# A change to a kernel

A Trainium2 kernel in Tile. Each change is traced through the code before it is run; then its result is given, and at the end why.

## The inputs

From the reference program:

~~~python
D_MODEL = 2048
BATCH = 1
SEQ = 512
DEPTH = 1
CHUNK = 64
PLE_DIM = 256
DN_HEADS = 16
DN_HEAD_DIM = 128
DN_WIDTH = DN_HEADS * DN_HEAD_DIM
SHORT_CONV = 4
CONV_CH = D_MODEL
CONV_KERNEL = 31
N_BRANCHES = 2
EPS = 1e-6
IN_SIZES = (3 * DN_WIDTH,
            DN_WIDTH,
            DN_HEADS,
            DN_HEADS,
            2 * CONV_CH,
            CONV_CH,
            N_BRANCHES * D_MODEL)
IN_COLS = sum(IN_SIZES)
kernel_name = "hybrid_gdn_conformer_streaming_block"
_drawn_inputs = setup_inputs
def setup_inputs(seed: int = 0) -> dict:
    key = jax.random.key(seed)
    ks = jax.random.split(key, 24)
    f32 = jnp.float32
    nrm = lambda k, shape, s: jax.random.normal(k, shape, f32) * s
    gain = lambda k, shape: 1.0 + 0.05 * jax.random.normal(k, shape, f32)
    dt = jnp.exp(jax.random.uniform(ks[7], (DEPTH, DN_HEADS), f32, np.log(1e-3), np.log(1e-1)))
    return {
        "x": nrm(ks[0], (BATCH, SEQ, D_MODEL), 1.0),
        "p": nrm(ks[1], (DEPTH, BATCH, SEQ, PLE_DIM), 1.0),
        "g_pre": gain(ks[2], (DEPTH, D_MODEL)),
        "w_in": nrm(ks[3], (DEPTH, D_MODEL, IN_COLS), D_MODEL ** -0.5),
        "b_gate": nrm(ks[4], (DEPTH, N_BRANCHES * D_MODEL), 0.02),
        "w_conv_qkv": nrm(ks[5], (DEPTH, SHORT_CONV, 3 * DN_WIDTH), SHORT_CONV ** -0.5),
        "a_log": jnp.log(jax.random.uniform(ks[6], (DEPTH, DN_HEADS), f32, 1.0, 16.0)),
        "dt_bias": dt + jnp.log(-jnp.expm1(-dt)),
        "g_dn_out": gain(ks[8], (DEPTH, DN_HEAD_DIM)),
        "w_dw": nrm(ks[9], (DEPTH, CONV_KERNEL, CONV_CH), CONV_KERNEL ** -0.5),
        "b_dw": nrm(ks[10], (DEPTH, CONV_CH), 0.02),
        "ln_g": gain(ks[11], (DEPTH, CONV_CH)),
        "ln_b": nrm(ks[12], (DEPTH, CONV_CH), 0.02),
        "w_br_a": nrm(ks[13], (DEPTH, DN_WIDTH, D_MODEL), DN_WIDTH ** -0.5),
        "w_br_b": nrm(ks[14], (DEPTH, CONV_CH, D_MODEL), CONV_CH ** -0.5),
        "w_out": nrm(ks[15], (DEPTH, D_MODEL, D_MODEL), D_MODEL ** -0.5),
        "g_post": gain(ks[16], (DEPTH, D_MODEL)),
        "w_ple_gate": nrm(ks[17], (DEPTH, D_MODEL, D_MODEL), D_MODEL ** -0.5),
        "w_ple_proj": nrm(ks[18], (DEPTH, PLE_DIM, D_MODEL), PLE_DIM ** -0.5),
        "g_ple": gain(ks[19], (DEPTH, D_MODEL)),
    }
def setup_inputs(seed=0):
    import zlib
    import numpy as np
    out = dict(_drawn_inputs(seed))
    spreads = {}
    factors = {'b_gate': 8.0, 'b_dw': 4.292, 'ln_g': 3.024, 'ln_b': 8.0}
    for name, (base, spread) in spreads.items():
        noise = np.random.default_rng([zlib.crc32(name.encode()), seed]).standard_normal(out[name].shape)
        drawn = base * np.exp(spread * noise) if base else spread * noise
        out[name] = __import__('jax').numpy.asarray(drawn.astype(out[name].dtype))
    for name, factor in factors.items():
        out[name] = (out[name] * factor).astype(out[name].dtype)
    return out
~~~

## The kernel

This version passes the check below. Parts that the changes do not touch are left out, as marked.

~~~python
from collections import deque
from contextlib import ExitStack
import numpy as np
import concourse.bass as bass
import concourse.tile as tile
from concourse import mybir
F32 = mybir.dt.float32
F32R = mybir.dt.float32r
AF = mybir.ActivationFunctionType
ALU = mybir.AluOpType
AX = mybir.AxisListType.X
P = 128
T = 512
NTT = T // P
D = 2048
NK = D // P
NH = 16
CHUNK = 64
EPS = 1e-6
PLE = 256
# ... lines 21 to 38 stand in the diff
V_ALOG = V_GDN + 1
V_DT = V_ALOG + NH
V_COLS = V_DT + NH
C_ID = 0
C_SWAP = 128
C_CUM = 256
# ... lines 45 to 70 left out
def _body(ctx, tc, A, out):
    nc = tc.nc
    PSUM = bass.MemoryType.PSUM
    mm = nc.tensor.matmul
    const = ctx.enter_context(tc.tile_pool(name="const", bufs=1, side="right"))
    rawp = ctx.enter_context(tc.tile_pool(name="rawp", bufs=3, side="right"))
    ring = ctx.enter_context(tc.tile_pool(name="ring", bufs=4))
    hpool = ctx.enter_context(tc.tile_pool(name="hpool", bufs=32))
    slots = ctx.enter_context(tc.tile_pool(name="slots", bufs=21, side="right"))
    small = ctx.enter_context(tc.tile_pool(name="small", bufs=2, side="right"))
    dram = ctx.enter_context(tc.tile_pool(name="dram", bufs=1, space=bass.MemoryType.DRAM))
# ... lines 82 to 84 left out
    ident = cst[:, C_ID:C_ID + P]
    half_c = const.tile([P, 8], F32, name="half_c")
    nc.gpsimd.memset(half_c, 0.5)
    mhalf_c = const.tile([P, 8], F32, name="mhalf_c")
    nc.gpsimd.memset(mhalf_c, -0.5)
    pin = tc.keep_in_program_order
    def cc(col, n=P):
        return cst[:, col:col + n]
    def vv(col, n=1):
# ... lines 94 to 99 stand in the diff
        src = prep_src.popleft()
        raw = rawp.tile([P, 1024], F32, tag="raw", name="raw", bufs=3)
        nc.sync.dma_start(raw, src)
        for q in range(2):
            rq = raw[:, q * T:(q + 1) * T]
# ... lines 105 to 111 stand in the diff
    def next_piece():
        while len(prepped) < 3 and prep_src:
            prep()
        return prepped.popleft()
    jobs = deque()
    active = []
    def spawn(gen, period, key=None):
        active.append([gen, period, period, key])
    def tick():
        for a in list(active):
            a[2] -= 1
            if a[2] <= 0:
                steps = next(a[0], "end")
                if steps == "end":
                    active.remove(a)
                else:
                    a[2] = steps or a[1]
    def finish(key=None):
        while any(key is None or a[3] == key for a in active):
            for a in list(active):
                if (key is None or a[3] == key) and next(a[0], "end") == "end":
                    active.remove(a)
    def run_jobs():
        while jobs:
            jobs.popleft()()
    gps = ctx.enter_context(tc.tile_pool(name="gps", bufs=2, space=PSUM, side="right"))
    def w_in_tile(t):
        return A["w_in"][t]
# ... lines 140 to 159 left out
    hT = []
# ... lines 161 to 173 left out
        ps = [xps.tile([P, T], F32, tag="xp", name="e_ps") for _ in range(NTT)]
# ... lines 175 to 182 left out
        for tt in range(NTT):
# ... lines 184 to 187 left out
    def load_x():
        with tc.tile_pool(name="xin", bufs=1) as xin, tc.tile_pool(name="xps", bufs=6, space=PSUM) as xps:
# ... lines 190 to 219 left out
            for k in range(NK):
                ps = xps.tile([P, T], F32, tag="xp", name="xp")
                for tt in range(NTT):
                    nc.tensor.transpose(ps[:, tt * P:(tt + 1) * P], xs[tt][:, k * P:(k + 1) * P], ident)
                hh = hpool.tile([P, T], F32R, tag="h", name="hh")
                hl = hpool.tile([P, T], F32R, tag="h", name="hl")
                nc.scalar.activation(hh, ps, AF.Copy, scale=vv(V_GPRE + k))
# ... lines 227 to 247 stand in the diff
    OPND = {"P1": "A11", "Q5": "S1", "P7": "S3", "P6": "S2", "P3": "S4", "P2": "A12", "Q4": "A22"}
    def stepper(gen, n=1):
        def f(k=None):
            for _ in range(n):
                next(gen, None)
        return f
    def z_phase():
        ctx_z = ExitStack()
        zs = ctx_z.enter_context(tc.tile_pool(name="zs", bufs=32))
        zps = ctx_z.enter_context(tc.tile_pool(name="zps", bufs=6, space=PSUM))
        S = {n: [None] * 4 for n in ("S1", "S2", "S3", "S4")}
        def tt_(dst, a, b, op):
            nc.vector.tensor_tensor(dst, a, b, op)
        def split_s(name, k2, src):
            hi = zs.tile([P, T], F32R, tag="S", name="zoh", bufs=32)
            nc.scalar.copy(hi, src)
            lo = zs.tile([P, T], F32R, tag="S", name="zol", bufs=32)
            tt_(lo, src, hi.bitcast(F32), ALU.subtract)
            S[name][k2] = (hi, lo)
        def form():
            for k2 in range(4):
# ... lines 269 to 273 left out
                s1 = slots.tile([P, T], F32, tag="s", name="zsf")
                s3_ = slots.tile([P, T], F32, tag="s", name="zsf")
# ... lines 276 to 288 left out
                for kk, c in both:
                    tt_(s1[:, c], s1[:, c], hf[kk + 8][:, LO], ALU.add)
                split_s("S4", k2, s1)
                yield
        def opnd(name, kk, t):
            if name in S:
                c = (kk % 2) * 256 + t * P
# ... lines 296 to 342 stand in the diff
                while len(sources) < 4 and entries:
                    enter()
                src = sources.popleft()
                cnt["piece"] += 1
                if cnt["piece"] % 3:
                    w = ring.tile([P, 1024], F32R, tag="w", name="w")
                    hi, lo = w[:, 0:T], w[:, T:]
                else:
                    hi, lo = [slots.tile([P, T], F32R, tag="s", name="zw") for _ in range(2)]
# ... lines 352 to 355 left out
        def run(products, side=None):
            ps = {pr: [zps.tile([P, T], F32, tag="z", name="zp") for _ in range(2)] for pr in products}
            for q in range(4):
                for pr in products:
                    for n in range(2):
                        wh, wl = piece()
                        for t in range(2):
                            lh, ll = opnd(OPND[pr], 2 * q + n, t)
                            mm(ps[pr][t], lh, wh, start=q + n == 0, stop=False)
                            mm(ps[pr][t], ll, wh, start=False, stop=False)
                            mm(ps[pr][t], lh, wl, start=False, stop=q == 3 and n == 1)
                    if side:
                        side()
# ... lines 369 to 394 stand in the diff
            for t in range(2):
                tt_(u2[t], ps["P6"][t], s1[t], ALU.add)
                tt_(d[t], s5[t], u2[t], ALU.subtract)
# ... lines 398 to 412 stand in the diff
    z_phase()
    def ba_job():
        ps = gps.tile([P, T], F32, tag="g", name="g")
        for qt in range(4):
            hi, lo = next_piece()
            both = hi_lo[id(hi)]
# ... lines 419 to 432 left out
    heads_ctx = ExitStack()
    hd = heads_ctx.enter_context(tc.tile_pool(name="hd", bufs=2))
    wps = heads_ctx.enter_context(tc.tile_pool(name="wps", bufs=2, space=PSUM))
    sps = heads_ctx.enter_context(tc.tile_pool(name="sps", bufs=4, space=PSUM))
    hp1 = heads_ctx.enter_context(tc.tile_pool(name="hp1", bufs=1))
# ... lines 438 to 460 left out
        for tt in range(NTT):
# ... lines 462 to 530 left out
        blk = hp1.tile([P, P], F32R, name="blk")
# ... lines 532 to 550 left out
            ed = hd.tile([P, 2, NTT, 64], F32, tag="W", name="E_mk", bufs=1)
# ... lines 552 to 561 left out
    o_a = [None] * NH
# ... lines 563 to 565 left out
        nc.scalar.activation(y, ps, AF.Copy, scale=vv(w0 + 3))
# ... lines 567 to 570 left out
    def evac_k(h):
        def f(ps):
            y = conv4(ps, 16 + h)
            kc = hd.tile([P, T], F32, tag="kc", name="kc", bufs=2)
            nc.scalar.activation(kc, y, AF.Silu)
            kq = hd.tile([P, NTT, 4, 64], F32, tag="kq", name="kq", bufs=4)
            nc.gpsimd.tensor_copy(kq[:, :, 0::3, :], kc.rearrange("p (t x i) -> p t x i", x=2, i=64))
            hstate[h].update(kc=kc, kq=kq)
        return f
    def evac_q(h):
        def f(ps):
            y = conv4(ps, h)
            nc.scalar.activation(hstate[h]["kq"][:, :, 1:3, :], y.rearrange("p (t x i) -> p t x i", x=2, i=64), AF.Silu)
        return f
    def evac_v(h):
        def f(ps):
            y = conv4(ps, 32 + h)
            vc = hd.tile([P, T], F32, tag="vc", name="vc", bufs=2)
            nc.scalar.activation(vc, y, AF.Silu)
            hstate[h].update(vc=vc)
        return f
    def head_scan(g, hh, G):
# ... lines 593 to 599 left out
        S = None
        for c in range(8):
# ... lines 602 to 617 left out
            if c < 7:
# ... lines 619 to 627 left out
                S = S2
# ... lines 629 to 635 left out
        for tt in range(NTT):
# ... lines 637 to 644 left out
        for tt in range(NTT):
# ... lines 646 to 649 left out
        for tt in range(NTT):
            nc.tensor.transpose(po[:, tt].rearrange("p x i -> p (x i)"), O[:, tt, :], ident)
        yield
        oa = slots.tile([P, T], F32, tag="s", name="oa")
# ... lines 654 to 656 left out
        o_a[h] = oa
    def group(g):
# ... lines 659 to 662 left out
        sq = hd.tile([P, 8], F32, tag="sq", name="sq")
        nk = hd.tile([P, 8], F32, tag="nk", name="nk")
        c_all = hd.tile([P, 8], F32, tag="c_all", name="c_all")
        W = hd.tile([P, 8, 2, 64], F32, tag="W", name="W", bufs=1)
        Ec = E.rearrange("p h t i -> p (h t) i")
        junk = hd.tile([P, P], F32, tag="junk", name="junk", bufs=1)
        heads = []
# ... lines 670 to 672 left out
        for hh, h, s4, kq, kc, vc in heads:
# ... lines 674 to 688 left out
        for hh, h, s4, kq, kc, vc in heads:
# ... lines 690 to 696 left out
        for hh, h, s4, kq, kc, vc in heads:
# ... lines 698 to 706 left out
        for hh, h, s4, kq, kc, vc in heads:
# ... lines 708 to 715 left out
        for hh, h, s4, kq, kc, vc in heads:
# ... lines 717 to 764 left out
        py = wps.tile([P, 8, 32], F32, tag="w", name="py")
# ... lines 766 to 791 left out
        while scans:
            wait = None
            for s in list(scans):
                got = next(s, "end")
                if got == "end":
                    scans.remove(s)
# ... lines 798 to 819 stand in the diff
            nc.scalar.activation(sg, ps, AF.Sigmoid)
            sg_t[i] = sg
        return f
    def dwconv(i, u):
        w0 = V_DW + i * TAPS
        y = cpool[0].tile([P, T], F32, tag=cpool[1], name="uc")
        nc.scalar.activation(y, u, AF.Identity, scale=vv(w0 + TAPS - 1), bias=vv(V_BDW + i))
        yield
        for s in range(1, TAPS):
            nc.vector.scalar_tensor_tensor(y[:, s:], u[:, 0:T - s], vv(w0 + TAPS - 1 - s), y[:, s:], ALU.mult, ALU.add)
            yield
        if i == 0:
            acc.append(slots.tile([P, T], F32, tag="s", name="acc"))
            nc.gpsimd.tensor_copy(acc[0], y)
        else:
# ... lines 835 to 877 stand in the diff
    def presum():
        for jp in range(2):
            for q in range(4):
                cs = [slice(n * T, n * T + T) for n in range(2)]
                a = [slots.tile([P, T], F32, tag="s", name="wsum") for n in range(2)]
# ... lines 883 to 895 left out
                yield from give(a, T1)
                yield from give(b, T3)
                yield from take(a, B22, True)
                yield 24
                yield from give(a, T2)
# ... lines 901 to 969 stand in the diff
            nc.scalar.activation(u, u, AF.Silu, scale=vv(V_LNG + i), bias=vv(V_LNB + i))
            yield
            if i + 3 < NK:
                load_zb(i + 3)
            nc.vector.tensor_tensor(u, u, zb[i], ALU.mult)
            uh = low(0, "uh")
            nc.scalar.copy(uh, u)
            ul = low(LOP if i < 33 - LOP else 0, "ul")
            nc.vector.tensor_tensor(ul, u, uh.bitcast(F32), ALU.subtract)
# ... lines 979 to 999 stand in the diff
    def sw_split(pool, tag, src):
        hi = pool.tile([P, T], F32R, tag=tag, name="oph")
        nc.scalar.copy(hi, src)
# ... lines 1003 to 1065 stand in the diff
    s3 = ctx.enter_context(tc.tile_pool(name="s3", bufs=20))
    fps = ctx.enter_context(tc.tile_pool(name="fps", bufs=6, space=PSUM))
    fsm = ctx.enter_context(tc.tile_pool(name="fsm", bufs=1))
    LOW, HIGH, ALL = (0, 1), (2, 3), (0, 1, 2, 3)
    SLOT, HP_, S3_ = (slots, "s"), (hpool, "h"), (s3, "s3")
    def unit(home, name, dt=F32):
        return home[0].tile([P, T], dt, tag=home[1], name=name)
    def bcast_row(src, j, home=S3_):
# ... lines 1074 to 1084 left out
    WHICH = {"P1": (WO, B11), "P2": (WO, B21), "P3": (WO, B22),
             "Q5": (sums, T1), "P6": (sums, T2), "P7": (sums, T3), "Q4": (sums, T4)}
    entries = deque()
# ... lines 1088 to 1091 left out
    def load(jp, pr, q):
        n = loads[0]
        loads[0] += 1
        if n < 3 or n % 8 in (1, 4, 7):
            raw = rawp.tile([P, 1024], F32, tag="raw", name="raw", bufs=3)
        else:
            raw = s3.tile([P, 1024], F32, tag="rw", name="rw", bufs=5)
        src, blk = WHICH[pr]
        nc.sync.dma_start(raw, src[jp, blk, q])
        sources.append(raw)
    def split_piece():
        src = sources.popleft()
        n = count[0]
        count[0] += 1
        two = []
# ... lines 1107 to 1114 left out
        hi, lo = two
# ... lines 1116 to 1127 left out
        wh, wl = piece
# ... lines 1129 to 1140 left out
        return gps.tile([P, T], F32, tag="g", name="f")
    def run(products, side=None):
        ps = {}
        for q in range(4):
            for pr in products:
                piece = next_piece_sw()
                if q == 0:
                    ps[pr] = [bank() for _ in range(2)]
                for t in range(2):
                    mms(ps[pr][t], pr, piece, q, t)
                if side:
                    side()
        return ps
    def snap(home, ps):
        t = unit(home, "snap")
        nc.scalar.copy(t, ps)
        return t
    def add(dst, a, b):
        nc.vector.tensor_tensor(dst, a, b, ALU.add)
        return dst
    def minus(dst, a, b):
        nc.vector.tensor_tensor(dst, a, b, ALU.subtract)
        return dst
# ... lines 1164 to 1170 left out
        def f(tt, n, c):
            j = 2 * jp + n
            junk = unit(S3_, "fjunk")
            nc.scalar.activation(junk, c, AF.Square, accum_out=ssm[:, tt, j:j + 1])
            nc.vector.tensor_tensor(c, c, gp[n], ALU.mult)
            x1[tt][j] = c
# ... lines 1177 to 1193 left out
    def post(tts, xr):
        rm = inv_rms(ssm[:, tts[0]:tts[0] + 2, :], f"m{tts[0]}")
        for j in range(4):
# ... lines 1197 to 1199 left out
            for k2 in (2 * j, 2 * j + 1):
# ... lines 1201 to 1204 left out
                xh = unit(HP_, "xh", F32R)
                nc.scalar.copy(xh, ps)
                xl = unit(HP_, "xl", F32R)
                nc.vector.tensor_tensor(xl, ps, xh.bitcast(F32), ALU.subtract)
                x1T[k2, tts[0] // 2] = (xh, xl)
                yield
# ... lines 1211 to 1227 stand in the diff
    ps = run(("Q5",))
    s5 = [snap(S3_, x) for x in ps["Q5"]]
# ... lines 1230 to 1247 stand in the diff
    s5 = [snap(SLOT, x) for x in ps["Q5"]]
    xr = load_x_again(LOW, HP_)
    ps = run(("P6",))
    u2 = [add(unit(SLOT, "u2"), ps["P6"][t], s1[t]) for t in range(2)]
    d = [minus(unit(SLOT, "d"), s5[t], u2[t]) for t in range(2)]
    ps = run(("P3",))
    for t in range(2):
# ... lines 1255 to 1261 stand in the diff
    for t in range(2):
        fin(2 + t, 1, minus(s5[t], s5[t], u3[t]))
    xr = load_x_again(HIGH, SLOT)
    prep_src.extend(A["w_ple_gate"][j, kp] for j in (0, 0, 1, 2) for kp in range(8))
    ps = run(("Q4",), stepper(pgen, 3))
    drain(pgen)
    for t in range(2):
        fin(2 + t, 0, add(u3[t], ps["Q4"][t], u3[t]))
    def gemm_tm(lhs, evac, tts=ALL, side=None):
        ps = {tt: bank() for tt in tts}
        for k in range(NK):
            wh, wl = next_piece()
            if side:
                side(k)
            for tt in tts:
                lh, ll = lhs(k, tt)
# ... lines 1278 to 1280 left out
        for tt in tts:
# ... lines 1282 to 1284 left out
        for tt in range(NTT):
            e_t4[tt][j] = unit(S3_ if j < 2 else SLOT, "e")
            nc.sync.dma_start(e_t4[tt][j], pe_dram[j, tt])
    held = []
# ... lines 1289 to 1291 left out
            hold_raw[0] = rawp.tile([P, 1024], F32, tag="raw", name="raw", bufs=3)
            nc.sync.dma_start(hold_raw[0], A["w_ple_gate"][3, k // 2])
        rq = hold_raw[0][:, (k % 2) * T:(k % 2 + 1) * T]
        if k < 14:
            pool, tag, bufs = (s3, "rw", 5) if k < 5 else (s3, "wx", 5) if k < 10 else (ring, "w", 4)
            w = pool.tile([P, 1024], F32R, tag=tag, name="wh", bufs=bufs)
# ... lines 1298 to 1305 left out
        def f(tt, ps):
            e = e_t4[tt][3]
            sg = slots.tile([P, T], F32, tag="s", name="fsg")
            for h in range(2):
                c = slice(h * 256, h * 256 + 256)
                nc.scalar.activation(sg[:, c], ps[:, c], AF.Sigmoid)
                nc.vector.tensor_tensor(e[:, c], sg[:, c], e[:, c], ALU.mult)
                junk = slots.tile([P, T], F32, tag="s", name="fjunk")
                nc.scalar.activation(junk[:, c], e[:, c], AF.Square, accum_out=ssp[:, tt, 3 + h:4 + h])
            nc.vector.tensor_tensor(sg, e, gp, ALU.mult)
            e_t4[tt][3] = sg
        return f
    def ple_evac(j, gp):
        def f(tt, ps):
            sg = slots.tile([P, T], F32, tag="s", name="fsg")
            nc.scalar.activation(sg, ps, AF.Sigmoid)
            s = e_t4[tt][j]
            nc.vector.tensor_tensor(s, sg, s, ALU.mult)
            junk = slots.tile([P, T], F32, tag="s", name="fjunk")
            nc.scalar.activation(junk, s, AF.Square, accum_out=ssp[:, tt, j:j + 1])
            nc.vector.tensor_tensor(s, s, gp, ALU.mult)
# ... lines 1327 to 1331 left out
    for _ in pgen:
# ... lines 1333 to 1342 left out
    for tt in range(NTT):
        ps = bank()
# ... lines 1345 to 1356 left out
def _cm_tiles(w, cols):
    t = np.stack([w[:, c:c + P] for c in cols])
    return np.ascontiguousarray(t.reshape(len(cols), 2, 8, P, P).transpose(0, 1, 3, 2, 4).reshape(len(cols), 2, P, 8 * P))
def _tm_tiles(w):
    k = w.shape[0] // (2 * P)
    return np.ascontiguousarray(w.reshape(k, 2, P, 4, T).transpose(3, 0, 2, 1, 4).reshape(4, k, P, 2 * T))
def _sw_tiles(w):
    t = w.reshape(2, 4, 2, P, 2, 2, T).transpose(4, 0, 5, 1, 3, 2, 6)
    t = np.stack([t[:, 0, 0], t[:, 0, 1], t[:, 1, 1], t[:, 1, 0]], axis=1)
    return np.ascontiguousarray(t.reshape(2, 4, 4, P, 2 * T))
def _cols(v):
    return v.reshape(-1, P).T
def kernel(**inputs):
    import concourse.bacc as _bacc
# ... lines 1371 to 1381 stand in the diff
        "x": np.ascontiguousarray(a["x"]),
        "pT": np.ascontiguousarray(a["p"][0].T.reshape(2, P, T)),
        "vecs": np.ascontiguousarray(vecs),
# ... lines 1385 to 1392 stand in the diff
        "g_post": np.ascontiguousarray(a["g_post"].reshape(1, D)),
        "g_ple": np.ascontiguousarray(a["g_ple"].reshape(1, D)),
    }
    nc = _bacc.Bacc("TRN2", target_bir_lowering=False, num_devices=1, dynamic_dma_scratch_size=1024)
    feed, aps = {}, {}
# ... lines 1398 to 1407 left out
~~~

## The check

Each version is built for the chip and then run in the instruction-level simulator with its race detector on. The run must end, and the outputs must be finite and agree with the reference within bounds. A version can fail by a data race, a semaphore race, a deadlock, NaN or inf, wrong values, a read of memory that it has not written, or a refusal by the build. The simulator fills memory that was never written with NaN and refuses most reads of bytes that still belong to an earlier tile. Tile gives a tile its slot at its first write; tiles of one tag take their slots in the order in which the code first writes them, while other ready work may be reordered; a deadlock over slots is found when the kernel is built.

## Change 1, to the kernel above

~~~diff
--- before.py
+++ after.py
@@ -21,18 +21,16 @@
 TAPS = 31
 LOP = 23
 HP = 4
-CP = 6
+CP = 4
 QKV_TILES = 48
 Z_TILE0 = 48
 BA_TILE = 64
 GLU_TILE0 = 65
 ZB_TILE0 = 97
-GATE_TILE0 = 113
 V_GPRE = 0
 V_CONV = V_GPRE + NK
 V_DW = V_CONV + QKV_TILES * 4
-V_BG = V_DW + NK * TAPS
-V_BDW = V_BG + 32
+V_BDW = V_DW + NK * TAPS
 V_LNG = V_BDW + NK
 V_LNB = V_LNG + NK
 V_GDN = V_LNB + NK
@@ -94,6 +92,7 @@
         return vec[:, col:col + n]
     prep_src = deque()
     prepped = deque()
+    low_part = [nc.vector]
     def prep():
         if not prep_src:
             return
@@ -105,7 +104,7 @@
             w = ring.tile([P, 1024], F32R, tag="w", name="w")
             hi, lo = w[:, 0:T], w[:, T:]
             nc.scalar.copy(hi, rq)
-            nc.vector.tensor_tensor(lo, rq, hi.bitcast(F32), ALU.subtract)
+            low_part[0].tensor_tensor(lo, rq, hi.bitcast(F32), ALU.subtract)
             hi_lo[id(hi)] = w.rearrange("p (s c) -> p s c", s=2)
             prepped.append((hi, lo))
     hi_lo = {}
@@ -227,21 +226,15 @@
                 nc.vector.scalar_tensor_tensor(hl, ps, vv(V_GPRE + k), hh.bitcast(F32), ALU.mult, ALU.subtract)
                 hT.append((hh, hl))
     z_dram = dram.tile([NH, P, NTT, P], F32, name="z_dram")
-    g_dram = dram.tile([2 * NK, P, T], F32, name="g_dram")
+    g_dram = dram.tile([2, NTT, 4, P, T], F32, name="g_dram")
     zb_dram = dram.tile([NK, P, T], F32, name="zb_dram")
-    def gate_tile(i, src=True):
-        def f(ps):
-            t = slots.tile([P, T], F32, tag="s", name="gt")
-            nc.scalar.activation(t, ps, AF.Sigmoid, bias=vv(V_BG + i))
-            nc.sync.dma_start(g_dram[i], t)
-        gemm_cm(w_in_tile(GATE_TILE0 + i) if src else None, hT, f)
-    def zb_tile(i):
+    def zb_tile(i, src=True):
         def f(ps):
             t = slots.tile([P, T], F32, tag="s", name="zb")
             nc.scalar.activation(t, ps, AF.Silu)
             nc.sync.dma_start(zb_dram[i], t)
-        gemm_cm(w_in_tile(ZB_TILE0 + i), hT, f)
-    first_src = [w_in_tile(GATE_TILE0)[0], w_in_tile(GATE_TILE0)[1]]
+        gemm_cm(w_in_tile(ZB_TILE0 + i) if src else None, hT, f)
+    first_src = [w_in_tile(ZB_TILE0)[0], w_in_tile(ZB_TILE0)[1]]
     load_x()
     LO, HI = slice(0, 256), slice(256, 512)
     B11, B12, B22, B21 = range(4)
@@ -296,47 +289,48 @@
                 return [x[:, c:c + P] for x in S[name][kk // 2]]
             c = (256 if name == "A22" else 0) + t * P
             return [x[:, c:c + P] for x in hT[kk if name == "A11" else kk + 8]]
-        WZ = A["w_z"]
+        WZ = {g: A["w_" + g] for g in ("z", "ga", "gb")}
         entries, sources, pieces = deque(), deque(), deque()
         tz = {}
         cnt = dict(load=0, piece=0)
-        def load(jp, blk, q):
+        def load(grp, jp, blk, q):
             cnt["load"] += 1
             if cnt["load"] <= 4 or cnt["load"] % 5 in (2, 4):
                 two = [slots.tile([P, T], F32, tag="s", name="zraw") for _ in range(2)]
                 for n in range(2):
-                    nc.sync.dma_start(two[n], WZ[jp, blk, q][:, n * T:(n + 1) * T])
+                    nc.sync.dma_start(two[n], WZ[grp][jp, blk, q][:, n * T:(n + 1) * T])
                 return two
             raw = rawp.tile([P, 1024], F32, tag="raw", name="raw", bufs=3)
-            nc.sync.dma_start(raw, WZ[jp, blk, q])
+            nc.sync.dma_start(raw, WZ[grp][jp, blk, q])
             return [raw[:, 0:T], raw[:, T:]]
-        def acc(t, jp, blk, q):
-            nc.gpsimd.dma_start(t, WZ[jp, blk, q], accum_op=ALU.add)
+        def acc(t, grp, jp, blk, q):
+            nc.gpsimd.dma_start(t, WZ[grp][jp, blk, q], accum_op=ALU.add)
         def parts(t):
             return [t[:, 0:T], t[:, T:]]
-        def e_a(jp, q):
-            b11, b12 = load(jp, B11, q), load(jp, B12, q)
+        def e_a(grp, jp, q):
+            b11, b12 = load(grp, jp, B11, q), load(grp, jp, B12, q)
             tz[q] = zs.tile([P, 1024], F32, tag="t", name="zt", bufs=4)
             t = parts(tz[q])
             for n in range(2):
                 tt_(t[n], b11[n], b12[n], ALU.add)
             return [b11, t]
-        def e_b(jp, q):
-            b22, b12 = load(jp, B22, q), load(jp, B12, q)
+        def e_b(grp, jp, q):
+            b22, b12 = load(grp, jp, B22, q), load(grp, jp, B12, q)
             t = parts(tz[q])
             for n in range(2):
                 tt_(t[n], t[n], b22[n], ALU.add)
                 tt_(b12[n], b12[n], b22[n], ALU.add)
             return [t, b12, b22]
-        def e_c(jp, q):
-            acc(tz[q], jp, B21, q)
-            return [load(jp, B21, q), parts(tz[q])]
-        for jp in range(2):
-            for e in (e_a, e_b, e_c):
-                entries.extend((e, jp, q) for q in range(4))
+        def e_c(grp, jp, q):
+            acc(tz[q], grp, jp, B21, q)
+            return [load(grp, jp, B21, q), parts(tz[q])]
+        for grp in WZ:
+            for jp in range(2):
+                for e in (e_a, e_b, e_c):
+                    entries.extend((e, grp, jp, q) for q in range(4))
         def enter():
-            e, jp, q = entries.popleft()
-            for src in e(jp, q):
+            e, *where = entries.popleft()
+            for src in e(*where):
                 sources.extend(src)
         def piece():
             while len(pieces) < 4 and (sources or entries):
@@ -369,26 +363,41 @@
             return ps
         def unit_s(name):
             return slots.tile([P, T], F32, tag="s", name=name)
-        def fin(tt, j, c):
+        def fin(grp, tt, j, c):
+            if grp != "z":
+                nc.scalar.activation(c, c, AF.Sigmoid)
+                nc.sync.dma_start(g_dram["ga gb".split().index(grp), tt, j], c)
+                return
             nc.scalar.activation(c, c, AF.Silu)
             cv = c.rearrange("p (h d) -> p h d", d=P)
             for a in (0, 64):
                 nc.sync.dma_start(z_dram[4 * j:4 * j + 4, 64 - a:128 - a, tt, :].rearrange("h p d -> p h d"), cv[a:a + 64])
+        def bias_rows(grp, jp):
+            rows = [unit_s("zbias") for _ in range(2)]
+            for n in range(2):
+                c = ("ga gb".split().index(grp) * 4 + 2 * jp + n) * T
+                nc.scalar.dma_start(rows[n], A["b_gate"][:, c:c + T].broadcast_to([P, T]))
+            tt_(rows[1], rows[1], rows[0], ALU.add)
+            return rows
         gen = form()
-        gate_tile(0, False)
+        zb_tile(0, False)
         for i in range(1, FILL):
             if i == FILL - 1:
                 jobs.extend([enter, enter])
-            gate_tile(i)
+            zb_tile(i)
         spawn(gen, 7, "form")
         run_jobs()
-        for jp in range(2):
+        for grp, jp in [(g, n) for g in WZ for n in range(2)]:
+            rows = None if grp == "z" else bias_rows(grp, jp)
             ps = run(("P1", "Q5"), stepper(gen, 2))
             s1, s5 = [], []
-            for home, pr in ((s1, "P1"), (s5, "Q5")):
+            for n, (home, pr) in enumerate(((s1, "P1"), (s5, "Q5"))):
                 for t in range(2):
                     home.append(unit_s("zsn"))
-                    nc.scalar.copy(home[t], ps[pr][t])
+                    if rows:
+                        tt_(home[t], ps[pr][t], rows[n], ALU.add)
+                    else:
+                        nc.scalar.copy(home[t], ps[pr][t])
             ps = run(("P6", "P7", "P3"))
             d = [unit_s("zd") for _ in range(2)]
             u2 = [unit_s("zu") for _ in range(2)]
@@ -398,15 +407,15 @@
                 tt_(u2[t], ps["P7"][t], u2[t], ALU.add)
             for t in range(2):
                 tt_(d[t], ps["P3"][t], d[t], ALU.add)
-                fin(t, 2 * jp + 1, d[t])
+                fin(grp, t, 2 * jp + 1, d[t])
                 tt_(s5[t], s5[t], u2[t], ALU.subtract)
-                fin(2 + t, 2 * jp + 1, s5[t])
+                fin(grp, 2 + t, 2 * jp + 1, s5[t])
             ps = run(("P2", "Q4"))
             for t in range(2):
                 tt_(s1[t], ps["P2"][t], s1[t], ALU.add)
-                fin(t, 2 * jp, s1[t])
+                fin(grp, t, 2 * jp, s1[t])
                 tt_(u2[t], ps["Q4"][t], u2[t], ALU.add)
-                fin(2 + t, 2 * jp, u2[t])
+                fin(grp, 2 + t, 2 * jp, u2[t])
         finish("form")
         ctx_z.close()
     FILL = 5
@@ -798,22 +807,13 @@
                 else:
                     wait = got
             yield wait
-    rest = deque([lambda i=i: zb_tile(i) for i in range(NK)] + [lambda i=i: gate_tile(i) for i in range(FILL, NK)]
-                 + [lambda i=i: gate_tile(NK + i) for i in range(NK)])
-    for g in range(NH // 2):
-        pair = (2 * g, 2 * g + 1)
-        for h in pair:
-            gemm_cm(w_in_tile(16 + h), hT, evac_k(h))
-            gemm_cm(w_in_tile(h), hT, evac_q(h))
-            gemm_cm(w_in_tile(32 + h), hT, evac_v(h))
-        jobs.append(lambda g=g: spawn(group(g), HP, "heads"))
-        for _ in range(2):
-            rest.popleft()()
     u_t = [None] * NK
     done = [0]
     acc = []
     sg_t = {}
     cpool = [slots, "s"]
+    ups = None
+    waiting = deque()
     def evac_glu_b(i):
         def f(ps):
             sg = cpool[0].tile([P, T], F32, tag=cpool[1], name="sg")
@@ -835,43 +835,26 @@
             nc.gpsimd.tensor_tensor(acc[0], acc[0], y, ALU.add)
         nc.sync.dma_start(u_dram[i], y)
         done[0] += 1
+    def convs():
+        while done[0] < NK:
+            if waiting:
+                yield from dwconv(*waiting.popleft())
+            else:
+                yield
     def evac_glu_a(i):
         def f(ps):
-            u = sg_t.pop(i)
-            nc.vector.tensor_tensor(u, ps, u, ALU.mult)
-            spawn(dwconv(i, u), CP)
+            sg = sg_t.pop(i)
+            u = ups.tile([P, T], F32, tag="u", name="up") if ups else sg
+            nc.vector.tensor_tensor(u, ps, sg, ALU.mult)
+            waiting.append((i, u))
         return f
+    def glu_b(i):
+        gemm_cm(w_in_tile(GLU_TILE0 + 16 + i), hT, evac_glu_b(i))
+    def glu_a(i):
+        gemm_cm(w_in_tile(GLU_TILE0 + i), hT, evac_glu_a(i))
     def glu_pair(i):
-        gemm_cm(w_in_tile(GLU_TILE0 + 16 + i), hT, evac_glu_b(i))
-        gemm_cm(w_in_tile(GLU_TILE0 + i), hT, evac_glu_a(i))
-    mixed = [None] * NK
-    gate_b = [None] * NK
-    for i in range(4):
-        rest.popleft()()
-    glu_pair(0)
-    run_jobs()
-    finish("heads")
-    heads_ctx.close()
-    s2_ctx = ExitStack()
-    lop = s2_ctx.enter_context(tc.tile_pool(name="lop", bufs=LOP))
-    s2 = s2_ctx.enter_context(tc.tile_pool(name="s2", bufs=40 - LOP))
-    cpool[:] = [s2, "s2"]
-    def low(n, name, dt=F32R):
-        return lop.tile([P, T], dt, tag="lop", name=name) if n < LOP else s2.tile([P, T], dt, tag="s2", name=name)
-    oT = []
-    def split_oa():
-        for h in range(NH):
-            oh = low(2 * h, "oh")
-            nc.scalar.copy(oh, o_a[h])
-            ol = low(2 * h + 1, "ol")
-            nc.vector.tensor_tensor(ol, o_a[h], oh.bitcast(F32), ALU.subtract)
-            oT.append((oh, ol))
-            yield
-    spawn(split_oa(), 7, "oa")
-    def evac_ya(i):
-        def f(ps):
-            nc.vector.tensor_tensor(mixed[i], ps, mixed[i], ALU.mult)
-        return f
+        glu_b(i)
+        glu_a(i)
     WO = A["w_out"]
     T1, T2, T3, T4 = range(4)
     sums = dram.tile([2, 4, 4, P, 1024], F32, name="wo_sums")
@@ -901,69 +884,130 @@
                 yield from take(a, B21, True)
                 yield 24
                 yield from give(a, T4)
-    def load_gate(i):
-        mixed[i] = slots.tile([P, T], F32, tag="s", name="gt")
-        nc.sync.dma_start(mixed[i], g_dram[i])
-    rest.popleft()()
-    glu_pair(1)
+    rest = deque([lambda i=i: zb_tile(i) for i in range(FILL, NK)] + [f for i in range(2) for f in (lambda i=i: glu_b(i), lambda i=i: glu_a(i))])
+    for g in range(NH // 2):
+        pair = (2 * g, 2 * g + 1)
+        for h in pair:
+            gemm_cm(w_in_tile(16 + h), hT, evac_k(h))
+            gemm_cm(w_in_tile(h), hT, evac_q(h))
+            gemm_cm(w_in_tile(32 + h), hT, evac_v(h))
+        jobs.append(lambda g=g: spawn(group(g), HP, "heads"))
+        if g == 0:
+            jobs.append(lambda: spawn(presum(), 13, "presum"))
+        for _ in range(2):
+            if rest:
+                rest.popleft()()
+    mixed = [[None] * 4 for _ in range(NTT)]
+    gate_b = [[None] * 4 for _ in range(NTT)]
+    jobs.append(lambda: spawn(convs(), CP, "convs"))
+    for i in range(2, 5):
+        glu_pair(i)
+    run_jobs()
+    finish("heads")
+    heads_ctx.close()
+    s2_ctx = ExitStack()
+    lop = s2_ctx.enter_context(tc.tile_pool(name="lop", bufs=LOP))
+    s2 = s2_ctx.enter_context(tc.tile_pool(name="s2", bufs=40 - LOP))
+    yps = s2_ctx.enter_context(tc.tile_pool(name="yps", bufs=4, space=PSUM))
+    ups = s2_ctx.enter_context(tc.tile_pool(name="ups", bufs=2, space=PSUM))
+    cpool[:] = [s2, "s2"]
+    low_part[0] = nc.gpsimd
+    def low(n, name, dt=F32R):
+        return lop.tile([P, T], dt, tag="lop", name=name) if n < LOP else s2.tile([P, T], dt, tag="s2", name=name)
+    oT = []
+    def split_oa():
+        for h in range(NH):
+            oh = low(2 * h, "oh")
+            nc.scalar.copy(oh, o_a[h])
+            ol = low(2 * h + 1, "ol")
+            nc.vector.tensor_tensor(ol, o_a[h], oh.bitcast(F32), ALU.subtract)
+            oT.append((oh, ol))
+            yield
+    spawn(split_oa(), 7, "oa")
+    branch_ps = {}
+    def branch(W, j, q, lhs, evac, side=None):
+        prep_src.extend([W[j, 2 * q], W[j, 2 * q + 1]])
+        def job():
+            if q == 0:
+                branch_ps[j] = [yps.tile([P, T], F32, tag="y", name="yp") for _ in range(NTT)]
+            ps = branch_ps[j]
+            for k in range(4 * q, 4 * q + 4):
+                wh, wl = next_piece()
+                if side:
+                    side(k)
+                for tt in range(NTT):
+                    b = slice(tt * P, (tt + 1) * P)
+                    lh, ll = lhs[k]
+                    mm(ps[tt], lh[:, b], wh, start=k == 0, stop=False)
+                    tick()
+                    mm(ps[tt], lh[:, b], wl, start=False, stop=False)
+                    tick()
+                    mm(ps[tt], ll[:, b], wh, start=False, stop=k == NK - 1)
+                    tick()
+            if q == 3:
+                for tt in range(NTT):
+                    evac(j, tt, ps[tt])
+        jobs.append(job)
+    def evac_ya(j, tt, ps):
+        nc.vector.tensor_tensor(mixed[tt][j], ps, mixed[tt][j], ALU.mult)
+    def load_gate(j):
+        for tt in range(NTT):
+            mixed[tt][j] = slots.tile([P, T], F32, tag="s", name="gt")
+            nc.sync.dma_start(mixed[tt][j], g_dram[0, tt, j])
+    ya = [(j, q) for j in range(4) for q in range(4)]
+    def next_ya():
+        j, q = ya.pop(0)
+        if q == 1:
+            jobs.append(lambda: load_gate(j))
+        branch(A["w_br_a"], j, q, oT, evac_ya)
+    glu_pair(5)
     jobs.append(lambda: finish("oa"))
-    for i in range(3):
-        jobs.append(lambda i=i: load_gate(i))
-    jobs.append(lambda: spawn(presum(), 10, "presum"))
-    nglu = 2
-    for i in range(NK):
-        gemm_cm(A["w_br_a"][i], oT, evac_ya(i))
-        if i + 3 < NK:
-            jobs.append(lambda i=i: load_gate(i + 3))
-        if i + 5 < NK:
-            rest.popleft()()
-        if nglu < NK:
-            glu_pair(nglu)
-            nglu += 1
+    for i in range(6, NK):
+        glu_pair(i)
+        next_ya()
     uT = [None] * NK
     zb = [None] * NK
     ones = cc(C_ONES)
+    def hp(name):
+        return hpool.tile([P, T], F32, tag="h", name=name)
     def layer_norm():
-        while done[0] < NK:
-            yield
         for i in range(NK):
-            u_t[i] = s2.tile([P, T], F32, tag="s2", name="ur")
+            while done[0] <= i:
+                yield
+            u_t[i] = hp("ur")
             nc.sync.dma_start(u_t[i], u_dram[i])
-            yield 3
-        pm = lps.tile([P, T], F32, tag="l", name="mean_ps")
+            yield 1
+        low_part[0] = nc.vector
+        pm = ups.tile([P, T], F32, tag="u", name="sum_ps")
         mm(pm, ones, acc[0], start=True, stop=True)
-        mean = low(0, "mean", F32)
-        nc.vector.tensor_scalar(mean, pm, 1.0 / D, None, ALU.mult)
-        acc2 = low(0, "acc2", F32)
+        mean = ups.tile([P, T], F32, tag="u", name="mean_ps")
+        nc.scalar.activation(mean, pm, AF.Copy, scale=1.0 / D)
+        acc2 = hp("acc2")
+        yield 6
         for i in range(NK):
             u = u_t[i]
             nc.vector.tensor_tensor(u, u, mean, ALU.subtract)
-            sq = low(0, "lsq", F32) if i else acc2
+            sq = hp("lsq") if i else acc2
             nc.scalar.activation(sq, u, AF.Square)
             if i:
                 nc.vector.tensor_tensor(acc2, acc2, sq, ALU.add)
-            yield 12
-        yield
-        pvr = lps.tile([P, T], F32, tag="l", name="var_ps")
+            yield 6
+        pvr = ups.tile([P, T], F32, tag="u", name="var_ps")
         for tt in range(NTT):
             mm(pvr[:, tt:tt + 1], acc2[:, tt * P:(tt + 1) * P], ones[:, 0:1], start=True, stop=True)
-        yield
         var = lnp.tile([P, NTT], F32, name="var")
         nc.vector.tensor_scalar(var, pvr[:, 0:NTT], 1.0 / D, EPS, ALU.mult, ALU.add)
         rst = lnp.tile([P, NTT], F32, name="rst")
         nc.gpsimd.tensor_tensor(rst, var, mhalf_c[:, 0:NTT], ALU.pow)
-        dg = low(0, "dg", F32)
+        dg = hp("dg")
         for tt in range(NTT):
             nc.vector.tensor_scalar(dg[:, tt * P:(tt + 1) * P], ident, rst[:, tt:tt + 1], None, ALU.mult)
-        yield
-        yield
-        prs = lps.tile([P, T], F32, tag="l", name="rstd_ps")
-        mm(prs, ones, dg, start=True, stop=True)
-        rstd = low(0, "rstd", F32)
-        nc.scalar.copy(rstd, prs)
         for i in range(3):
             load_zb(i)
-        yield
+        yield 12
+        rstd = ups.tile([P, T], F32, tag="u", name="rstd_ps")
+        mm(rstd, ones, dg, start=True, stop=True)
+        yield 6
         for i in range(NK):
             u = u_t[i]
             nc.vector.tensor_tensor(u, u, rstd, ALU.mult)
@@ -979,21 +1023,19 @@
             uT[i] = (uh, ul)
             yield
     def load_zb(i):
-        zb[i] = low(0, "zb", F32)
+        zb[i] = hp("zb")
         nc.sync.dma_start(zb[i], zb_dram[i])
-    jobs.append(lambda: spawn(layer_norm(), 7))
-    while rest:
-        rest.popleft()()
-    mixT = [None] * NK
-    def evac_yb(i):
-        def f(ps):
-            gt = gate_b[i]
-            nc.vector.tensor_tensor(gt, ps, gt, ALU.mult)
-            m = mixed[i]
-            nc.vector.tensor_tensor(m, m, gt, ALU.add)
-            added.add(i)
-        return f
-    added = set()
+    norm = layer_norm()
+    jobs.append(lambda: spawn(norm, 4, "norm"))
+    while ya:
+        next_ya()
+    added = [0] * 4
+    def evac_yb(j, tt, ps):
+        gt = gate_b[tt][j]
+        nc.vector.tensor_tensor(gt, ps, gt, ALU.mult)
+        m = mixed[tt][j]
+        nc.vector.tensor_tensor(m, m, gt, ALU.add)
+        added[j] += 1
     AW = {n: [None] * 4 for n in ("A11", "S1", "S2", "S3", "S4")}
     CC = [None] * 8
     Sf = {}
@@ -1003,63 +1045,80 @@
         lo = pool.tile([P, T], F32R, tag=tag, name="opl")
         nc.vector.tensor_tensor(lo, src, hi.bitcast(F32), ALU.subtract)
         return hi, lo
+    cm = {}
     def halves(k2):
         for n in range(2):
             yield 2 * k2 + n, slice(n * 256, n * 256 + 256)
-    def combine(k2):
+    def turned(kk):
+        ps = gps.tile([P, T], F32, tag="g", name="tp")
+        for tt in range(NTT):
+            c = (kk % 4) * P
+            nc.tensor.transpose(ps[:, tt * P:(tt + 1) * P], mixed[tt][kk // 4][:, c:c + P], ident)
+        return ps
+    def combine_low(k2):
+        while added[k2 // 2] < NTT:
+            yield
         ah = hpool.tile([P, T], F32R, tag="h", name="ah")
         al = hpool.tile([P, T], F32R, tag="h", name="al")
+        s3_ = hpool.tile([P, T], F32, tag="h", name="sf")
+        for kk, c in halves(k2):
+            ps = turned(kk)
+            yield 2
+            cm[kk] = slots.tile([P, T], F32, tag="s", name="cm")
+            nc.scalar.copy(cm[kk], ps)
+            nc.scalar.copy(ah[:, c], cm[kk][:, LO])
+            nc.vector.tensor_tensor(al[:, c], cm[kk][:, LO], ah[:, c].bitcast(F32), ALU.subtract)
+            nc.vector.tensor_tensor(s3_[:, c], cm[kk][:, LO], cm[kk][:, HI], ALU.subtract)
+            yield
+        AW["A11"][k2] = (ah, al)
+        Sf[k2] = s3_
+    def combine_high(k2):
+        while added[k2 // 2 + 2] < NTT:
+            yield
+        two = [turned(kk + 8) for kk, _ in halves(k2)]
+        yield 2
         s1 = slots.tile([P, T], F32, tag="s", name="sf")
+        for ps, (kk, c) in zip(two, halves(k2)):
+            CC[kk] = sw_split(hpool, "h", ps)
+        yield
+        for ps, (kk, c) in zip(two, halves(k2)):
+            nc.vector.tensor_tensor(s1[:, c], cm[kk][:, HI], ps[:, HI], ALU.subtract)
+        AW["S1"][k2] = sw_split(hpool, "h", s1)
+        yield
         for kk, c in halves(k2):
-            while not (kk in added and kk + 8 in added):
-                yield
-            nc.vector.tensor_tensor(s1[:, c], mixed[kk][:, HI], mixed[kk + 8][:, HI], ALU.subtract)
-            nc.scalar.copy(ah[:, c], mixed[kk][:, LO])
-            nc.vector.tensor_tensor(al[:, c], mixed[kk][:, LO], ah[:, c].bitcast(F32), ALU.subtract)
-            yield
-        AW["A11"][k2] = (ah, al)
-        AW["S1"][k2] = sw_split(hpool, "h", s1)
-        yield
-        s3_ = slots.tile([P, T], F32, tag="s", name="sf")
-        s4 = slots.tile([P, T], F32, tag="s", name="sf")
-        for kk, c in halves(k2):
-            nc.vector.tensor_tensor(s3_[:, c], mixed[kk][:, LO], mixed[kk][:, HI], ALU.subtract)
-            nc.vector.tensor_tensor(s1[:, c], s1[:, c], mixed[kk][:, LO], ALU.subtract)
-        yield
-        for kk, c in halves(k2):
-            nc.vector.tensor_tensor(s4[:, c], mixed[kk + 8][:, LO], s1[:, c], ALU.add)
+            nc.vector.tensor_tensor(s1[:, c], s1[:, c], cm[kk][:, LO], ALU.subtract)
         AW["S2"][k2] = sw_split(slots, "s", s1)
         yield
-        AW["S4"][k2] = sw_split(slots, "s", s4)
-        Sf[k2] = s3_
-        yield
-        for kk, c in halves(k2):
-            CC[kk] = sw_split(hpool, "h", mixed[kk + 8])
-            yield
+        for ps, (kk, c) in zip(two, halves(k2)):
+            nc.vector.tensor_tensor(s1[:, c], ps[:, LO], s1[:, c], ALU.add)
+        AW["S4"][k2] = sw_split(slots, "s", s1)
+        yield
     def split_mixed():
-        for k2 in range(4):
-            yield from combine(k2)
+        for part, k2 in ((combine_low, 0), (combine_low, 1), (combine_high, 0), (combine_high, 1),
+                         (combine_low, 2), (combine_low, 3), (combine_high, 2), (combine_high, 3)):
+            yield from part(k2)
     def split_s3():
         for k2 in range(4):
             AW["S3"][k2] = sw_split(s3, "s3", Sf.pop(k2))
             yield
-    order = [k + 8 * n for k in range(8) for n in range(2)]
-    def load_gate_b(i):
-        gate_b[i] = s2.tile([P, T], F32, tag="s2", name="gb")
-        nc.sync.dma_start(gate_b[i], g_dram[NK + i])
-    jobs.append(finish)
-    for n in range(3):
-        jobs.append(lambda n=n: load_gate_b(order[n]))
-    for n, i in enumerate(order):
-        if n + 3 < NK:
-            jobs.append(lambda n=n: load_gate_b(order[n + 3]))
-        if n == 6:
+    def load_gate_b(j):
+        for tt in range(NTT):
+            gate_b[tt][j] = s2.tile([P, T], F32, tag="s2", name="gb")
+            nc.sync.dma_start(gate_b[tt][j], g_dram[1, tt, j])
+    def wanted(k):
+        while uT[min(k + 1, NK - 1)] is None:
+            next(norm)
+    mix = split_mixed()
+    for n, j in enumerate((0, 2, 1, 3)):
+        for q in range(4):
+            if q == 1:
+                jobs.append(lambda j=j: load_gate_b(j))
+            branch(A["w_br_b"], j, q, uT, evac_yb, wanted if n == 0 else None)
+        if n == 0:
+            jobs.append(lambda: finish())
             jobs.append(lambda: spawn(mix, 10, "mix"))
-        gemm_cm(A["w_br_b"][i], uT, evac_yb(i))
-    mix = split_mixed()
     lnp_ctx = ExitStack()
     lnp = lnp_ctx.enter_context(tc.tile_pool(name="lnp", bufs=1))
-    lps = lnp_ctx.enter_context(tc.tile_pool(name="lps", bufs=2, space=PSUM))
     run_jobs()
     lnp_ctx.close()
     s2_ctx.close()
@@ -1211,17 +1270,21 @@
     def drain(gen):
         for _ in gen:
             pass
-    for jp, prs in ((0, ("P1", "P2", "Q5", "P6", "P3", "P7", "Q4")), (1, ("P1", "Q5", "P6", "P3", "P2", "P7", "Q4"))):
+    for jp, prs in ((0, ("P1", "P7")), (1, ("P1",)), (0, ("P2", "Q5", "P6", "P3", "Q4")), (1, ("Q5", "P6", "P3", "P2", "P7", "Q4"))):
         entries.extend((jp, pr, q) for pr in prs for q in range(4))
     def opening():
+        yield from split_s3()
         yield from mix
-        yield from split_s3()
     gen = opening()
-    ps = run(("P1",), stepper(gen, 4))
-    drain(gen)
+    ps = run(("P1",), stepper(gen))
     s1 = [snap(S3_, x) for x in ps["P1"]]
     gp = [bcast_row(A["g_post"], j) for j in (0, 1)]
     fin = out_fin(0, gp)
+    ps = run(("P7",), stepper(gen, 2))
+    s7 = [snap(SLOT, x) for x in ps["P7"]]
+    ps = run(("P1",), stepper(gen, 3))
+    drain(gen)
+    s1b = [snap(HP_, x) for x in ps["P1"]]
     ps = run(("P2",))
     for t in range(2):
         fin(t, 0, add(unit(S3_, "c11"), ps["P2"][t], s1[t]))
@@ -1230,18 +1293,16 @@
     ps = run(("P6",))
     u2 = [add(s1[t], ps["P6"][t], s1[t]) for t in range(2)]
     d = [minus(unit(S3_, "d"), s5[t], u2[t]) for t in range(2)]
+    u3 = [add(u2[t], s7[t], u2[t]) for t in range(2)]
+    for t in range(2):
+        fin(2 + t, 1, minus(s5[t], s5[t], u3[t]))
     ps = run(("P3",))
     for t in range(2):
         fin(t, 1, add(d[t], ps["P3"][t], d[t]))
-    ps = run(("P7",))
-    u3 = [add(u2[t], ps["P7"][t], u2[t]) for t in range(2)]
-    for t in range(2):
-        fin(2 + t, 1, minus(s5[t], s5[t], u3[t]))
     ps = run(("Q4",))
     for t in range(2):
         fin(2 + t, 0, add(u3[t], ps["Q4"][t], u3[t]))
-    ps = run(("P1",))
-    s1 = [snap(SLOT, x) for x in ps["P1"]]
+    s1 = s1b
     gp = [bcast_row(A["g_post"], j) for j in (2, 3)]
     fin = out_fin(1, gp)
     ps = run(("Q5",))
@@ -1255,7 +1316,7 @@
         fin(t, 1, add(d[t], ps["P3"][t], d[t]))
     ps = run(("P2",))
     for t in range(2):
-        fin(t, 0, add(s1[t], ps["P2"][t], s1[t]))
+        fin(t, 0, add(unit(SLOT, "c11"), ps["P2"][t], s1[t]))
     pgen = post(LOW, xr)
     ps = run(("P7",), stepper(pgen))
     u3 = [add(u2[t], ps["P7"][t], u2[t]) for t in range(2)]
@@ -1371,11 +1432,11 @@
     from concourse.bass_utils import run_bass_kernel_spmd as _run
     a = {k: np.asarray(v)[0] for k, v in inputs.items()}
     w_in = a["w_in"]
-    cols = [c * P for c in range(64)] + [8192] + [8224 + c * P for c in range(80)]
+    cols = [c * P for c in range(64)] + [8192] + [8224 + c * P for c in range(48)]
     conv = a["w_conv_qkv"].reshape(4, QKV_TILES, P).transpose(2, 1, 0).reshape(P, QKV_TILES * 4)
     dw = a["w_dw"].reshape(TAPS, NK, P).transpose(2, 1, 0).reshape(P, NK * TAPS)
     vecs = np.concatenate([
-        _cols(a["g_pre"]), conv, dw, _cols(a["b_gate"]), _cols(a["b_dw"]), _cols(a["ln_g"]), _cols(a["ln_b"]),
+        _cols(a["g_pre"]), conv, dw, _cols(a["b_dw"]), _cols(a["ln_g"]), _cols(a["ln_b"]),
         a["g_dn_out"].reshape(P, 1), np.broadcast_to(a["a_log"], (P, NH)), np.broadcast_to(a["dt_bias"], (P, NH)),
     ], axis=1)
     arrays = {
@@ -1385,8 +1446,11 @@
         "consts": _constants(),
         "w_in": _cm_tiles(w_in, cols),
         "w_z": _sw_tiles(w_in[:, Z_TILE0 * P:(Z_TILE0 + NH) * P]),
-        "w_br_a": _cm_tiles(a["w_br_a"], [c * P for c in range(NK)]),
-        "w_br_b": _cm_tiles(a["w_br_b"], [c * P for c in range(NK)]),
+        "w_ga": _sw_tiles(w_in[:, 14368:14368 + D]),
+        "w_gb": _sw_tiles(w_in[:, 14368 + D:14368 + 2 * D]),
+        "b_gate": np.ascontiguousarray(a["b_gate"].reshape(1, 2 * D)),
+        "w_br_a": _tm_tiles(a["w_br_a"]),
+        "w_br_b": _tm_tiles(a["w_br_b"]),
         "w_out": _sw_tiles(a["w_out"]),
         "w_ple_gate": _tm_tiles(a["w_ple_gate"]),
         "w_ple_proj": _tm_tiles(a["w_ple_proj"])[:, 0],
~~~

### Trace

1. The hunks in order.
 - Constants: CP 6 to 4, GATE_TILE0 and V_BG removed, V_BDW moves down by 32.
 - `prep`: the low-part engine becomes `low_part[0]`.
 - `g_dram` becomes [2,4,4,P,T]. `gate_tile` is dropped and `zb_tile` takes over the opening.
 - `z_phase`: three groups z, ga, gb, with `bias_rows` and Sigmoid in `fin`.
 - Heads: `rest` is rebuilt, with `waiting`, `convs`, `ups`, and `presum` spawned at g == 0.
 - Branch a is token-major, with pools `yps` (4) and `ups` (2). `layer_norm` uses hpool and PSUM.
 - Branch b feeds `combine_low`/`combine_high`, with transposes through `gps`.
 - The w_out order changes: P1, P7, second P1 first.
 - Host: new arrays and columns.

2. Host columns. The sizes are 6144, 2048, 16, 16, 4096, 2048, 4096. Gates start at 6144+2048+32+4096+2048 = 14368, which matches `14368`. The list has 64+1+48 = 113 tiles, and ZB_TILE0+15 = 112 is the last. `vecs` drops `_cols(a["b_gate"])` exactly where V_BG stood, so V_BDW and later offsets match. V_COLS follows from the chain.

3. Bias through the Strassen-Winograd sums. Is adding row sums to P1 and Q5 right? Without bias c11 = P1+P2, c12 = Q5-u2+P3 with u2 = P6+P1, c21 = P1+P6+P7+Q4, and c22 = Q5-(u2+P7). `s1` receives `rows[0]` = b(2jp). `u2` then carries b0. c12 needs b1, so Q5 must carry b1+b0; `rows[1]` = b0+b1. c22 = Q5+b0+b1-(u3+b0) = b1, and c21 carries b0. Which n is which column: `fin(t, 2*jp, s1)` is block 0, matching n = 0. The signs close.

4. `bias_rows` reads `A["b_gate"][:, c:c+T].broadcast_to([P,T])` from a [1, 4096] array. The index is gate*4+2jp+n, at most 7, so c+T is 4096. `rows[n]` has [P,T], and its add takes two SBUF inputs. `tt_(home[t], ps, rows[n])` has one PSUM input. `s1` uses `rows[0]` for P1 and `s5` uses `rows[1]` for Q5.

5. z-phase generators. `entries` extends by group, and `e, *where` unpacks to (grp, jp, q). The source order per jp is e_a (P1,Q5), e_b (P6,P7,P3) and e_c (P2,Q4), unchanged. Each jp gives 4*(4+6+4) = 56 sources, which is what its seven products take. `tz[q]` is refilled in the next group as it was for jp = 1. The opening `jobs.extend([enter, enter])` still draws z entries. `S` and hT are complete before the groups.
 The z path stores `c` with silu; the gate path stores `c` at `g_dram[0 or 1, tt, j]`, each element once: tt 0..3, j 0..3. Readers use `g_dram[0,tt,j]` and `[1,tt,j]`.

6. Slots in the z-phase. Tag "s" has 21 slots. Live at a jp's start: 2 rows + 4 snaps, then d and u2 (4), plus `zraw` and `zw`. The rows are released after the snaps, before d and u2 are written. During run(P1,Q5), rows 2 plus up to four raw entries: this is 2 above the earlier footprint, but d and u2 add 4 later, so the peak of that later run does not grow. With `bias_rows` written before the run, its release depends on the four snap adds after the run. Pieces in flight: sources under 4 plus one entry of up to 6, of which raw shares take slots, and at most about three `zw` pairs. That is near 2+12+8 in the worst reading, but previous finals in flight are released by DMA alone. Order of release is forward. This stays possible rather than shown.

7. Convolutions and PSUM. During the heads, `gps` 2 + `wps` 2 + `sps` 4 = 8 banks. After closing: `gps` 2 + `yps` 4 + `ups` 2 = 8. `lps` is removed. With s2_ctx closed, `fps` 6 + 2 = 8. `rest` holds 11 zb tiles (5..15) plus 4 glu functions, 15, drained by 16 pops. `lambda i=i` binds in the comprehension.

 `waiting` items from pairs 0 and 1 have `sg` in slots until the conv ends. `convs` is spawned after all groups, one generator, in order. o_a takes up to 16 slots by then. Pairs 0..4 hold `u` in `sg` itself: u for 0, 1, 2, 3, 4. Is 16 oa + 5 u + acc + y above 21? The jobs run later in `run_jobs`: convs starts after the last group spawns. `gemm_cm`'s body is left out, so how far its jobs lag is unseen.

8. That pressure, by hand. `rest` is popped two per g: g = 0..4 take zb 5..14, g = 5 takes zb 15 and glu_b(0), g = 6 glu_a(0) and glu_b(1), g = 7 glu_a(1). `convs` is queued after g = 7's jobs, then pairs 2..4. A gemm of 16 k by 3 matmuls at one tick each is 48 ticks. A conv takes 32 steps of CP = 4, 128 ticks; a pair is about 96 ticks. Over pairs 2..4 (288 ticks) two convs finish. When sg(4) is written, live are u2, u3 and sg4 with perhaps u1, y and acc: about 6, besides the oa. At `finish("heads")` the oa reach 16, giving up to 22 in the harshest count. However, group 7 spans the same 288+ ticks, and its two oa are emitted last; the earlier 14 plus 6 is 20. At the end, conv 0 and 1 done, conv 2 in progress: u2, y2, u3, u4, acc = 5, plus 16 = 21. It equals the bound of 21. `presum` also uses slots: a of 2 and b of 2 per step, at period 13, in 8 rounds of about 308 ticks. Started at g = 0, about 8 gemms (384 ticks) per g give over 2700 ticks, so it should be finished by g = 7. The margin is tight but not over.

9. ya phase. `branch` loads W[j,2q], W[j,2q+1], each split to 2 pieces: 4 pieces per job, matching k in 4q..4q+3. `_tm_tiles` gives [4,8,P,1024], so index 2q+1 ≤ 7. The `evac` at q = 3 releases `yps`. Two j overlap: 4 banks force j+1 to await evacuation, forward order. `load_gate(j)` at q = 1 precedes q = 3's evac. mixed grows to 16 slots as oa are released after `finish("oa")`. `glu_pair(5)` precedes it. i = 6..15 interleaves ten ya jobs; `ups` holds the conv input, 2 banks, while `waiting` queues. u in PSUM is read by the vector and scalar engines, both legal. If a third u is written while convs lag, its write waits on a later conv; a conv needs 32*4 = 128 ticks, while a pair plus a ya quarter gives 96+48 = 144. Production is slower than the convs, so the backlog shrinks. The backlog of u2..u4 in slots at the switch is about 3; pair 5 arrives 96 ticks later, pair 6 at 192+. Backlog: conv k ends at 128(k+1) from the spawn, and u_k (k ≥ 5) arrives near 384+144(k-5). Conv 2 ends at 384, conv 5 at 768, when u5, u6 (528) and u7 (672) are live. Can u7 be written before u5's reads are traced?

10. Tracing u7 before u5 is released: `ups` has 2 slots, so u7's first write waits for release of u5, whose readers include vector ops emitted later in program order. The vector queue would hold u7's multiply ahead of u5's taps if order were strict. Step 1's language text says ready work may be reordered, and first writes of one tag are held in order. `gps` evacuation of u7's gemm would wait, while taps for u5 need no gemm. So no cycle closes this way unless `pin`, whose uses are left out, holds program order there.

11. `layer_norm`: `acc[0]` is complete once done = 16, since `while done[0] <= i` at i = 15 covers it. `mean`, `pm`, `pvr` and `rstd` rotate through two `ups` banks: pm is released after mean is written, pvr follows after pm. rstd follows mean's last subtract. `u - mean` has one PSUM input. `hp` uses hpool 32: 16 u, acc2, lsq, dg, zb, with hT dead after the glu pairs. `lnp` opens before `run_jobs`. `var` covers `pvr[:,0:4]`, all written. `rst` on gpsimd reads SBUF.
 `low_part[0] = nc.gpsimd` operates on SBUF ring and raw, legal.

12. `wanted(k)` calls `next(norm)` on a generator also ticked through `active`; a tick that ends it removes it. It runs only in the job, after spawn, outside the generator, so no re-entry. `mixed` is read by transposes after `added` reaches 4: `combine_low(k2)` needs j = k2//2, with kk = 0..3 in j = 0, and `combine_high` kk+8 in j = 2, matching (0,2,1,3). `gps` has 2 banks: `two` takes both while branch b uses `yps`. `CC` splits read PSUM by scalar and vector, one PSUM input each. `cm[kk]` takes slots as mixed j frees.
 S1 = A21-A11-style sums: s1 = cm.HI - ps.HI, S2 = S1-A11, S4 = A12-S2 by `ps.LO + (…)`, the same signs as the removed lines. S2's in-place s1 follows S1's split.

13. Final phase. `opening` runs `split_s3` first, which pops `Sf` 0..3; are all set? `Sf[3]` is set in `combine_low(3)`, the sixth part of `mix`. `branch` j = 1 is the third block, and j = 3's 192 ticks per block at period 10 follow: mix is spawned after block 0, with 4*192 − 192 = 576 ticks left. combine_low(2) needs j = 1, done at the third block's end, leaving 192 ticks. low(2) and low(3) yield `2`,1,2,1 each: delays 20+10+20+10 = 60 apiece, 120 in all, within 192. The earlier high(0), high(1) need j = 2, at the second block's end, and take about 60 each within block three. So `Sf[3]` is set before the end, by roughly 60 ticks.
 P1 then needs A11[0..3], set by the same parts. P7 needs S3, from `split_s3`: `stepper(gen)` fires once per piece, 4 in P1, so four S3 steps, complete. mix's rest, high(2) and high(3), then drains under P7 (2 each) and P1 (3 each). S1, S2 and S4 are used after the drain.
 Entries order: (0,P1,P7),(1,P1),(0,P2,Q5,P6,P3,Q4),(1,…) matches the runs, and `s7`, `s1b` keep P7 and P1. u3 = u2+s7 writes over u2 only after d has read it. "c11" in SLOT keeps s1b's HP slot separate.

14. Weighing. The algebra, indices, bank totals and readiness of operands close. The riskiest new access is the slot pool with oa, queued conv inputs and `acc`, counted at 21 of 21, then `ups` holding u7 behind u5, closed only by the freedom to reorder and the tick rates. A failure, if any, would most likely be a build deadlock over slots. The forecast is a pass with that reservation.

Verdict before the run: it passes the check (chance of passing: 66 in 100).

### Result

The version passed the check. It also gave the right result on a Trainium2 chip.

## Why change 1 passed

A near version deadlocked:

~~~text
DeadlockException: Deadlock detected!
Tile xh_20437 (needed by I-20438, InstTensorCopy from kernel.py::1265) is waiting for a slot of tag 'h' of pool 'hpool' (bufs=32); all of that tag's slots are held by snap_19219, snap_19221, xh_20029, xh_20054, xh_20125, xh_20134, xh_20157, xh_20166, xh_20189, xh_20198, xh_20268, xh_20291, xh_20322, xh_20337, xh_20368, xh_20391, xh_20422, xl_20031, xl_20056, xl_20127, xl_20136, xl_20159, xl_20168, xl_20191, xl_20200, xl_20270, xl_20293, xl_20324, xl_20339, xl_20370, xl_20393, xl_20424.
[cut]
~~~

From that version to this one:

~~~diff
--- before.py
+++ after.py
@@ -1061,5 +1061,5 @@
         ah = hpool.tile([P, T], F32R, tag="h", name="ah")
         al = hpool.tile([P, T], F32R, tag="h", name="al")
-        s3_ = slots.tile([P, T], F32, tag="s", name="sf")
+        s3_ = hpool.tile([P, T], F32, tag="h", name="sf")
         for kk, c in halves(k2):
             ps = turned(kk)
@@ -1317,5 +1317,5 @@
     ps = run(("P2",))
     for t in range(2):
-        fin(t, 0, add(s1[t], ps["P2"][t], s1[t]))
+        fin(t, 0, add(unit(SLOT, "c11"), ps["P2"][t], s1[t]))
     pgen = post(LOW, xr)
     ps = run(("P7",), stepper(pgen))
~~~

The tight place is tag `"h"` of `hpool`, 32 slots.

`post` stores `x1T[k2, tts[0] // 2] = (xh, xl)` for 8 values of `k2` and two token halves. That is 32 tiles, the whole pool, so a tile outliving the second `post` blocks it. Here `s1b = [snap(HP_, x) for x in ps["P1"]]` takes two. It fits when written because P1 alone reads A11, and its second run has ended.

`fin(t, 0, add(unit(SLOT, "c11"), ps["P2"][t], s1[t]))` saves the version: the snaps have their last read there, and the result that `fin` stores by `x1[tt][j] = c` sits in `slots`.

The near version added into `s1[t]`, turning each snap into a kept `x1` tile. Its message counts 2 snaps, 15 xh and 15 xl, 32 in all, with the sixteenth xh waiting. The snaps' later reader stands in left-out lines; the message shows them still held.

`s3_` also moved into `hpool`. A11 8, S1 8, CC 16 and Sf 4 would make 36. `yield from split_s3()` before `yield from mix` frees the four Sf; S1 and CC of the last two high parts add 12 to the 20 left, giving 32. No run shows the other order.

The trace in hindsight. No step found the limit that decided it. Step 13 noted "c11" in SLOT but did not count `hpool`; step 14 put the risk in slots and `ups`.

Step 8, "A conv takes 32 steps of CP = 4, 128 ticks", repeated in step 9: it yields 31 times, 124 ticks. Step 12, "S4 = A12-S2": the code adds, `ps[:, LO]` plus `s1`; "S1 = A21-A11-style": `cm[kk][:, HI]` minus `ps[:, HI]` is A21-A22. Step 13, "delays 20+10+20+10 = 60": `steps or a[1]` makes `yield 2` two ticks, so 24, and 48 for both parts, not 120. In the same step, "take about 60 each": a high part yields `2` once and nothing four times, 42 ticks.

Step 9, "384+144(k-5)": `glu_pair(6)` follows `glu_pair(5)` with no `branch` job between, so at the step's own ticks u6 comes at 480 and u7 at 624, not 528 and 672. Step 10, "Step 1's language text": the rule stands in the section on the check, not in step 1.

Steps 8 to 10 guessed `gemm_cm`'s ticks and the use of `pin`. The pass settles the doubts on slots and `ups`.

To carry over. When a result is added in place into a snapshot and then kept, count the tag's slots at the latest phase that fills the pool, here 32 `x1T` tiles in 32 slots, not only where the snapshot is written.
